# A change to a kernel

A Trainium2 kernel in raw Bass. Each change is traced through the code before it is run; then its result is given, and at the end why.

## The inputs

From the reference program:

~~~python
D_MODEL = 1024
BATCH = 1
SEQ = 256
DEPTH = 2
POOL_WINDOWS = (2, 4, 8, 16)
POOL_GROUPS = len(POOL_WINDOWS)
POOL_GROUP_DIM = D_MODEL // POOL_GROUPS
POOL_WIDTH = POOL_GROUPS * POOL_GROUP_DIM
ATTN_GROUPS = ((128, 1), (512, 4), (2048, 16))
HEADS_PER_GROUP = 4
N_HEADS = HEADS_PER_GROUP * len(ATTN_GROUPS)
HEAD_DIM = D_MODEL // 8
ATTN_WIDTH = N_HEADS * HEAD_DIM
ATTN_OUT = HEADS_PER_GROUP * HEAD_DIM
Q_BLOCK = 64
NEG_INF = -1e30
N_BUCKETS = 32
MAX_DISTANCE = 1024
D_FF = ((8 * D_MODEL // 3 + 255) // 256) * 256
CONV_WIDTH = 3
EPS = 1e-6
SPLITS = [int(s) for s in np.cumsum([POOL_WIDTH, ATTN_WIDTH, ATTN_WIDTH, ATTN_WIDTH, D_MODEL])]
IN_WIDTH = POOL_WIDTH + 3 * ATTN_WIDTH + 2 * D_MODEL
DEPTH_2 = 1
GRID_W = 64
CTX_LEN = 256
HEAD_DIM_2 = D_MODEL // 16
A_HEADS = 4
B_HEADS = 4
C_HEADS = 8
A_WIDTH = A_HEADS * HEAD_DIM_2
B_WIDTH = B_HEADS * HEAD_DIM_2
C_WIDTH = C_HEADS * HEAD_DIM_2
MIX_WIDTH = A_WIDTH + B_WIDTH + C_WIDTH
HGRN_CHUNK = 16
def setup_inputs(seed=0):
    out = dict(first_inputs(seed))
    for name, value in second_inputs(seed + 1).items():
        if name != "x":
            out[name + "_2"] = value
    return out
def setup_inputs(seed=0):
    import zlib
    import numpy as np
    out = dict(_drawn_inputs(seed))
    spreads = {}
    factors = {'pool_scale': 3.872,
     'norm1': 3.139,
     'conv_b': 17.528,
     'rel_bias': 2.947,
     'norm1_gain_2': 7.641,
     'norm2_gain_2': 36.6,
     'b_ada_2': 2.704,
     'hgrn_gn_gain_2': 64.0,
     'rwkv_w_up_2': 32.208,
     'rwkv_a0_2': 8.0,
     'rwkv_kk_scale_2': 64.0,
     'rwkv_k_a_2': 8.0,
     'rwkv_ln_gain_2': 64.0,
     'rwkv_ln_bias_2': 64.0,
     'na_q_gain_2': 64.0,
     'na_k_gain_2': 64.0,
     'na_rpb_2': 64.0,
     'b_router_group_2': 51.848,
     'b_router_expert_2': 64.0,
     'norm2': 5.626,
     'ctx_2': 3.043,
     'c_ctx_2': 4.304,
     'rwkv_w0_2': 8.0}
    for name, (base, spread) in spreads.items():
        noise = np.random.default_rng([zlib.crc32(name.encode()), seed]).standard_normal(out[name].shape)
        drawn = base * np.exp(spread * noise) if base else spread * noise
        out[name] = jnp.asarray(drawn.astype(out[name].dtype))
    for name, factor in factors.items():
        out[name] = (out[name] * factor).astype(out[name].dtype)
    return out
~~~

## The kernel

This version passes the check below. Parts that the changes do not touch are left out, as marked.

~~~python
from contextlib import ExitStack
import numpy as np
import concourse.bass as bass
from concourse import mybir
F32 = mybir.dt.float32
U32 = mybir.dt.uint32
ALU = mybir.AluOpType
ACT = mybir.ActivationFunctionType
AX_X = mybir.AxisListType.X
P = 128
D = 1024
KT = D // P
S = 256
# ... lines 14 to 17 left out
SLOTS, SLOTS_X = 4, 12
BLOCK = 4096
DMA_SCRATCH = 1024
R_SIZE = 36360
# ... lines 22 to 31 left out
FT = FF // P
# ... lines 33 to 40 left out
    jobs = [("x1", j, "dve") for j in range(4)]
# ... lines 42 to 78 left out
def first_blocks():
    blocks = []
    for l in range(DEPTH):
        ahead = {("up", 0): (8 * l, 8 * l + 1), ("up", 3): (8 * l + 2,), ("up", 4): (8 * l + 3,)}
# ... lines 83 to 138 left out
CTX = 256
T2 = S + CTX
# ... lines 141 to 149 left out
QUAD = 4
SLOTS_E = P // QUAD
TURNS = N_EXP // QUAD
TURN_BLOCKS = 3 * QUAD
CH = 64
NCH = T2 // CH
LCH = S // CH
# ... lines 157 to 245 left out
MIXER_STEPS = mixer_steps()
def group_jobs(stage, g):
# ... lines 248 to 259 stand in the diff
    if stage[0] == "M":
        return [("T1", 8 * g + n, "act"), ("XV", 8 * g + n, "act")]
    return [("XU", 8 * g + n, "dve")] if n < 5 else [("XTU", 8 * g + n, "dve")]
def by_halves(c):
    return 4 * (c % 2) + c // 2
def second_plan():
    jobs = [("vec", 0, "dve")]
# ... lines 267 to 321 left out
        at = MIXER_STEPS.index(("near", NA_PARTS * p + 1))
        behind = [job for step, g in MIXER_STEPS[:at] if step == "group" for job in group_jobs(*g)]
        order.insert(max(order.index(job) for job in behind[-1:] + [("ns", 2 * p, "dve")]) + 1, late)
    return order
# ... lines 326 to 332 stand in the diff
        order.insert(order.index(after) + 1, ("wout", j))
    bank, earlier, n = {}, {}, 0
    emptied_at = {job[:2]: at for at, job in enumerate(taken_order())}
    last, taken_at = [None] * 8, [-1] * 8
    tail = False
    for job in order:
        own = 1
        if job == ("mt", 0):
# ... lines 341 to 344 left out
            b = 3
        elif tail and ("y", 0) not in bank:
# ... lines 347 to 360 stand in the diff
    i = np.arange(P)
    blk = (i[:, None] // H2 == i[None, :] // H2).astype(np.float32)
# ... lines 363 to 415 left out
def build(nc, d, out):
    ctx = ExitStack()
    with ctx:
        def sb(name, shape, dt=F32):
            return ctx.enter_context(nc.sbuf_tensor(name, shape, dt))
        def sem(name):
            return ctx.enter_context(nc.semaphore(name))
        def rounded_views(*pieces):
            with ExitStack() as over:
                return [over.enter_context(nc.sbuf_tensor(name, shape, F32R if name[:3] != "gap" else F32))
# ... lines 426 to 428 left out
        wring = sb("wring", [P, SLOTS, BLOCK])
# ... lines 430 to 432 left out
        ident = sb("ident", [P, P])
# ... lines 434 to 451 left out
        R = sb("R", [P, R_SIZE])
        at = [0]
        def part(*shape):
            n = int(np.prod(shape))
            v = R[:, at[0]:at[0] + n]
            at[0] += n
            if len(shape) == 1:
                return v
            names = "abcd"[:len(shape)]
            return v.rearrange(f"p ({' '.join(names)}) -> p {' '.join(names)}", **dict(zip(names, shape)))
# ... lines 462 to 490 left out
        at[0] = logit_at
# ... lines 492 to 500 left out
        ps_p = ctx.enter_context(nc.psum_tensor("ps_p", [P, 1024], F32))
        ps_q = ctx.enter_context(nc.psum_tensor("ps_q", [P, 1024], F32))
        bank = [ps_p[:, 0:512], ps_p[:, 512:1024], ps_q[:, 0:512], ps_q[:, 512:1024]]
        ps_s = ctx.enter_context(nc.psum_tensor("ps_s", [P, 1024], F32))
        ps_t = ctx.enter_context(nc.psum_tensor("ps_t", [P, 1024], F32))
# ... lines 506 to 596 left out
        at[0] = 0
# ... lines 598 to 627 left out
        pB_r, pB_k, pB_v = part(2, S), part(2, T2), part(2, T2)
# ... lines 629 to 672 left out
        ring_at = [2 * BLOCK]
        def ring_part(*shape):
            n = int(np.prod(shape))
            v = wring[:, :, :].rearrange("p s n -> p (s n)")[:, ring_at[0]:ring_at[0] + n]
            ring_at[0] += n
            if len(shape) == 1:
                return v
            names = "abcd"[:len(shape)]
            return v.rearrange(f"p ({' '.join(names)}) -> p {' '.join(names)}", **dict(zip(names, shape)))
        XS, XP = ring_part(2, S), ring_part(2, S)
        Qd, Kd = ring_part(2, 2, S), ring_part(2, 2, S)
        Ksum = ring_part(2, S)
        AT, ATx = ring_part(2, ST, 2, P), ring_part(2, 2, 2, P)
        kcT, hst = ring_part(2, ST, A_W), ring_part(2, 2, P)
        assert ring_at[0] <= SLOTS * BLOCK
        IP, IS = fF[:, :, 0:S], fB[:, :, 0:S]
        ring_at[0] = 2 * BLOCK
# ... lines 690 to 707 stand in the diff
            w.G, w.W2 = w.T1, w.X
            w.ends = w.aa.rearrange("p (c t) -> p c t", t=64)
        assert ring_at[0] >= work_end
        kunit = ring_part(2, T2)
        nPT = ring_part(2, 4, P)
        kk_sq = (ring_part(T2), ring_part(T2))
        assert ring_at[0] <= SLOTS * BLOCK
        at[0] = r_area
        NN = part(4, 2, LCH, 64)
        rh = part(4, S)
# ... lines 718 to 736 stand in the diff
        at[0] = x_area
        yb, ysq, nSA, bo, gg = part(8, 64), part(8, 64), part(4, LCH, 64), part(8), part(8, 64)
        assert at[0] <= r_area
        at[0] = route_area
# ... lines 741 to 748 left out
        earlier, all_ones, sweep_from = moe_c[:, 0:P], moe_c[:, P:2 * P], moe_c[:, 2 * P:]
# ... lines 750 to 754 left out
        at[0] = turn_area
# ... lines 756 to 766 left out
        rpb_dram = nc.dram_tensor("window_bias", (C_HEADS, 7, P), F32, kind="Internal").ap()
# ... lines 768 to 770 left out
        full2, moe_full, moe_used = sem("full2"), sem("moe_full"), sem("moe_used")
        act_emptied2 = sem("act_emptied2")
# ... lines 773 to 780 left out
        dve_emptied2 = sem("dve_emptied2")
# ... lines 782 to 792 left out
        rstage_zero, fk_ready, lev_b = sem("rstage_zero"), sem("fk_ready"), sem("lev_b")
        def bank2(name, j):
# ... lines 795 to 800 stand in the diff
            who, n = EMPTIED2[job]
            eng.wait_ge(act_emptied2 if who == "act" else dve_emptied2, n)
# ... lines 803 to 843 left out
        def _(sp):
# ... lines 845 to 867 left out
            def flat(name, off, n, m):
# ... lines 869 to 871 left out
            def mod_at(part_of, c, ap):
                at_ = (part_of // 2) * P * 512 + (part_of % 2) * 2 * SLOTS_E * 512 + c * 512
# ... lines 874 to 942 left out
            for n, (l, name, j) in enumerate(BLOCKS1):
                if n >= SLOTS:
                    wait_free(n - SLOTS)
                if name == "ada":
                    src = d["w_ada_2"][0].rearrange("(p k) n -> p k n", p=P)[:, 2 * (j % 4):2 * (j % 4) + 2,
# ... lines 948 to 951 left out
                else:
                    src, k = source(l, name, j)
                size = src.shape[2] * k
                dst = wring[:, n % SLOTS, 0:size].rearrange("p (k n) -> p k n", k=k)
                if n == 0:
                    sp.dma_start(dst[:, 0:4, :], src[:, 0:4, :]).then_inc(first_in, 16)
                    dst, src = dst[:, 4:8, :], src[:, 4:8, :]
# ... lines 959 to 995 left out
            for n, (c, width) in enumerate(IN2):
# ... lines 997 to 1007 left out
                if n == 12:
# ... lines 1009 to 1013 left out
                    for q in range(2):
                        for r in range(6):
                            src = bass.AP(tensor=rpb_dram.tensor, offset=(1 - q + r) * P + 1,
# ... lines 1017 to 1027 left out
            def load_pair(sw_, pair, by_k=False):
                for odd in range(2):
                    for b in range(TURN_BLOCKS):
# ... lines 1031 to 1033 left out
                        first = pair * (2 * QUAD) + odd * QUAD
                        sp.wait_ge(moe_used, used_by(sw_, pair, m - SLOTS_X + 1))
                        if which < 2:
                            src = gates_d[which][bass.ds(first + c, 1)].rearrange("u (p k) n -> p u (k n)", p=P)
                            dst = expert_block(m).rearrange("p (u n) -> p u n", u=1)
                        elif by_k and odd and c >= 2:
                            src = gates_d[which][bass.ds(first, QUAD)].rearrange("u (p k) n -> p u k n", p=P)[:, :, c, :]
                            dst = expert_block(m).rearrange("p (u n) -> p u n", u=QUAD)
                        else:
                            src = gates_d[which][bass.ds(first + 2 * (c % 2), 2)].rearrange("u (p k) n -> p u k n", p=P)\
# ... lines 1044 to 1063 left out
        def _(pe):
# ... lines 1065 to 1096 left out
            for l in range(DEPTH):
# ... lines 1098 to 1114 left out
                def split_rows(name, j, xh, xl, tokens_out=False, low_ready=None, x_parts=None):
# ... lines 1116 to 1122 left out
                    last = k_tiles(name) - 1
# ... lines 1124 to 1228 left out
                for i in range(N_DOWN):
                    if l == DEPTH - 1 and i == 3:
                        wait_emptied(pe, l, ("up", FT - 1))
                        pe.wait_ge(vec_in, 16 * N_VEC2_DMA)
                        pe.transpose(bank2("vec", 0)[:, 0:N_VEC2], vrows[0:N_VEC2, :], ident[0:N_VEC2, 0:N_VEC2]).then_inc(full2, 1)
# ... lines 1234 to 1249 left out
            def fill(name, j):
                n = JOB2[(name, j)]
                assert n == done2[0], (name, j, JOBS2[done2[0]])
                done2[0] += 1
                return open_bank(name, j)
# ... lines 1255 to 1298 left out
            def heads64(b, chunks, lhs, rhs, start=True, stop=True, out=None, skip=False):
                for c in chunks:
                    for hd in range(2):
                        q = slice(64 * hd, 64 * hd + 64)
                        o = c if out is None else out(c)
                        mm = pe.matmul(b[q, 64 * o:64 * o + 64], lhs(q, c), rhs(q, c), start=start, stop=stop,
                                       skip_group_check=skip)
                return mm
            def to_parity(b, lhs, rhs):
                for n in range(NCH // 2):
                    for hd in range(2):
                        q = slice(64 * hd, 64 * hd + 64)
                        for par in range(2):
# ... lines 1312 to 1333 stand in the diff
            for j in range(4):
                turn4("xc", j, lambda k, t: ctxb[:, t, k * P:(k + 1) * P])
# ... lines 1336 to 1338 left out
            def level(name, j, parts):
                b = [fill(name, j + par) for par in range(2)]
                for i, (q_of, k_of, pr, ts, tq) in enumerate(parts):
                    for par in range(2):
                        q = slice(64 * par, 64 * par + 64)
                        mm = pe.matmul(b[par][:, i * P:(i + 1) * P], k_of[q, pr, ts * P:(ts + 1) * P],
                                       q_of[q, pr, tq * P:(tq + 1) * P], start=True, stop=True)
                        if i == len(parts) - 1:
                            mm.then_inc(full2, 1)
            idn = lambda q, c: ident[q, q]
# ... lines 1349 to 1354 stand in the diff
                w, x = work[pr], inputs_of(g)
                if stage == "gates":
                    q = slice(64 * dr, 64 * dr + 64)
                    b = fill("wz", g)
                    pe.matmul(b[:, :], wup[q, pr * P:(pr + 1) * P], pB_w[q, :], start=True, stop=True).then_inc(full2, 1)
                    b = fill("az", g)
# ... lines 1361 to 1377 stand in the diff
                    heads64(b, lat, ck_(x.kh), ck_(rg), out=lambda c: c + LCH).then_inc(full2, 1)
                elif stage == "G":
# ... lines 1380 to 1394 stand in the diff
                elif stage == "Psi":
                    wait_emptied2(pe, ("H", g))
# ... lines 1397 to 1403 stand in the diff
                        pe.wait_ge(inverse_begun, g + 1)
                    else:
                        wait_emptied2(pe, ("XU", 8 * g + n - 1))
# ... lines 1407 to 1413 stand in the diff
                    wait_emptied2(pe, ("XV", 8 * g + n))
                    if n < 5:
                        b = fill("XU", 8 * g + n)
                        to_parity(b, hh_(w.XT), hh_(w.T1)).then_inc(full2, 1)
                    else:
                        b = fill("XTU", 8 * g + n)
                        heads64(b, every, hh_(w.T1), hh_(w.XT), out=by_halves).then_inc(full2, 1)
# ... lines 1421 to 1447 left out
            for step, g in MIXER_STEPS:
# ... lines 1449 to 1520 left out
                elif step == "rope":
# ... lines 1522 to 1524 left out
                    src = (cq, cq, ck, ck)[g]
# ... lines 1526 to 1533 left out
                        pe.matmul(b[:, :], ones_blk, kk_sq[pr], start=True, stop=True).then_inc(full2, 1)
                elif step == "vtok":
# ... lines 1536 to 1542 stand in the diff
                    mm.then_inc(full2, 1)
                elif step == "bstart":
                    pe.wait_ge(th_ready, 1)
# ... lines 1546 to 1597 left out
            for i in range(1, 7):
# ... lines 1599 to 1612 left out
                elif i == 4:
                    wait_emptied2(pe, ("mt", 0))
# ... lines 1615 to 1766 left out
        def _(act_eng):
# ... lines 1768 to 1793 left out
            def turned(l, name, n):
                for j in range(4):
                    if (l, name, j) == (0, "x1", 2):
                        first_part(0)
                    wait_full(a, l, (name, j))
                    a.activation(half_tile(j, x_high, name == "x1"), half_bank((name, j), name == "x1"), ACT.Copy).then_inc(x_high_ready, 1)
            for l in range(DEPTH):
# ... lines 1801 to 1857 left out
                for g in range(4):
                    b = bank[JOB[("pool", g)] % 4]
                    wait_full(a, l, ("pool", g))
                    for kk in range(2):
                        k = 2 * g + kk
                        ins = a.activation(x_high[:, k, :], b[:, kk * S:(kk + 1) * S], ACT.Copy,
                                           scale=cols[:, V_PS + k:V_PS + k + 1])
# ... lines 1865 to 1894 left out
                for j in range(11):
# ... lines 1896 to 1898 left out
                    for kk in range(2):
                        f = 2 * j + kk
                        a.activation(act[:, f, :], b[:, kk * S:(kk + 1) * S], ACT.Identity,
                                     scale=cols[:, V_CW + FT + f:V_CW + FT + f + 1],
# ... lines 1903 to 1934 left out
            for j in range(4):
                t, c = j // 2, slice((j % 2) * 512, (j % 2 + 1) * 512)
# ... lines 1937 to 1940 left out
                a.wait_ge(sumsq2, 2 * j + 4)
            a.wait_ge(ms2, 2)
# ... lines 1943 to 1948 stand in the diff
                def rounded(j):
                    a.activation(hT_high[:, 2 * j:2 * j + 2, part_of], hT[:, 2 * j:2 * j + 2, part_of], ACT.Copy).then_inc(hT_ready, 1)
                for j in (0, 2):
                    b = full_bank((name, j))
                    for kk_ in range(2):
                        k = 2 * j + kk_
                        ins = a.activation(hT[:, k, part_of], b[:, kk_ * S:(kk_ + 1) * S], ACT.Identity,
                                           scale=mulT[:, c, k:k + 1], bias=mod_col(c, 0, k))
                    ins.then_inc(hT_act, 1)
                    a.wait_ge(hT_act, (first + j) // 2 + 1)
                    rounded(j)
                    a.wait_ge(hT_dve, (first + j) // 2 + 1)
# ... lines 1961 to 1968 stand in the diff
                        b = b.rearrange("p (c s) -> p c s", c=split)
                a.activation(dst, b, func, scale=scale).then_inc(act_emptied2, 1)
# ... lines 1971 to 1999 left out
            def near(i):
# ... lines 2001 to 2007 left out
                elif part_of == 4:
                    a.wait_ge(nexp_done, 2 * p + 2)
                    a.wait_ge(nsum_turned, p + 1)
                    for hd in range(2):
                        a.activation(nL[:, hd, :], nL[:, hd, :], ACT.Copy, scale=st[:, o + 4 + hd:o + 5 + hd]).then_inc(nprob_ready, 1)
# ... lines 2013 to 2017 left out
            def exponentials(g, second):
                x = inputs_of(g)
                a.wait_ge(exp_in, 2 * g + 1 + second)
                if second:
                    a.activation(x.kap, x.kap, ACT.Exp, scale=-DECAY).then_inc(exp_out, 1)
                else:
# ... lines 2024 to 2027 left out
                    a.activation(x.dend, x.cc[:, (CH - 1 if g < 2 else 0)::CH], ACT.Exp, scale=-DECAY).then_inc(exp_out, 1)
            def group_step(stage, g):
                dr, pr = g // 2, g % 2
                w = work[pr]
                if stage == "gates":
                    x = inputs_of(g)
                    for name, dst, vec in (("wz", x.sw, "rwkv_w0_2"), ("az", x.aa, "rwkv_a0_2")):
                        c = VEC2[vec][0] + g
                        b = full_bank((name, g))
                        a.activation(dst, b, ACT.Sigmoid, bias=cols2[:, c:c + 1]).then_inc(act_emptied2, 1)
                    if g == 3:
                        wait_emptied2(a, ("b", 7))
                        a.activation(pB_g, pB_g, ACT.Sigmoid).then_inc(th_ready, 1)
# ... lines 2041 to 2055 stand in the diff
                elif stage[0] == "M":
                    take(("T1", 8 * g + int(stage[-1])), w.T1[:, :, :])
                    take(("XV", 8 * g + int(stage[-1])), w.XT[:, :, :])
            for step, g in MIXER_STEPS:
# ... lines 2060 to 2069 left out
                elif step == "level" and LEVELS[g] >= COPY_FROM:
                    n = LEVELS[g]
                    for j in range(4):
                        dr, par = j // 2, j % 2
                        if dr == 0:
                            wait_emptied2(a, ("lev", 4 * (g - 1) + 2 + par))
# ... lines 2076 to 2098 left out
                elif step == "knorm":
                    a.wait_ge(kn_ready, 1)
                    a.activation(kk_sq[0], kk_sq[0], ACT.Sqrt)
# ... lines 2102 to 2108 stand in the diff
                    a.activation(pB_w, pB_w, ACT.Tanh).then_inc(th_ready, 1)
                elif step == "near":
# ... lines 2111 to 2138 left out
            for t in range(ST):
                a.activation(xs[:, t, :].rearrange("p (k q) -> p k q", k=KT), h[:, t, :].rearrange("p (q k) -> p k q", k=KT),
                             ACT.Copy, scale=st[:, 30 + t:31 + t]).then_inc(xs3_ready, 1)
# ... lines 2142 to 2146 left out
            def expert_turn(sw_, pair, odd):
                m0 = odd * TURN_BLOCKS
                a.wait_ge(moe_full, turn(sw_, pair, odd, 1, 8))
                for i in range(4):
                    ins = a.activation(xg[:, i, :], banks8[0][:, i * P:(i + 1) * P], ACT.Identity,
                                       scale=mulT[:, 2, i:i + 1], bias=mod2[:, 0, i:i + 1])
# ... lines 2153 to 2166 left out
        def _(v):
# ... lines 2168 to 2183 left out
            def second_vectors():
                wait_full2(v, ("vec", 0))
                v.tensor_copy(cols2, bank2("vec", 0)[:, 0:N_VEC2]).then_inc(dve_emptied2, 1)
# ... lines 2187 to 2250 left out
            def turned(l, name, n):
                for j in range(4):
                    if (l, name, j) == (0, "x1", 2):
                        first_part(0)
                    v.wait_ge(x_high_ready, 4 * (2 * l + n) + j + 1)
                    v.tensor_tensor(half_tile(j, x_low, name == "x1"), half_bank((name, j), name == "x1"),
                                    half_tile(j, x_high, name == "x1").bitcast(F32), ALU.subtract).then_inc(x_low_ready, 1)
                    if j:
                        v.wait_ge(x_low_ready, 4 * (2 * l + n) + j)
                        v.nop().then_inc(dve_emptied, 1)
                v.wait_ge(x_low_ready, 4 * (2 * l + n) + 4)
                v.nop().then_inc(dve_emptied, 1)
# ... lines 2263 to 2447 left out
            def x2_evac(name, c, first):
# ... lines 2449 to 2456 left out
                for j in range(4):
                    v.wait_ge(hT_ready, first + j + 1)
                    v.tensor_tensor(hT_low[:, 2 * j:2 * j + 2, part_of], hT[:, 2 * j:2 * j + 2, part_of],
                                    hT_high[:, 2 * j:2 * j + 2, part_of].bitcast(F32), ALU.subtract).then_inc(dve_emptied2, 1)
# ... lines 2461 to 2474 left out
            def shift(j):
# ... lines 2476 to 2488 left out
                ins.then_inc(dve_emptied2, 1)
            def level_f(n):
# ... lines 2491 to 2496 left out
                if n <= len(LEVELS):
# ... lines 2498 to 2500 left out
                    for r in range(2):
                        shape = [P, S // (2 * bw), bw]
# ... lines 2503 to 2507 left out
            def near_logits(p, hd):
# ... lines 2509 to 2517 left out
                v.tensor_scalar(L[:, S:T2], b[:, S:T2], H2 ** -0.5, None, ALU.mult).then_inc(dve_emptied2, 1)
# ... lines 2519 to 2521 left out
            def near(i):
# ... lines 2523 to 2525 left out
                if part_of == 1 and p:
                    b = full_bank(("no", p - 1))
                    t = (p - 1) % 2
                    v.tensor_copy(mixT[:, 4 + (p - 1) // 2, t * P:(t + 1) * P], b[:, 0:P]).then_inc(dve_emptied2, 1)
# ... lines 2530 to 2535 left out
            def merge(n, dr):
                return rw_merge[:, 6 * dr + n:6 * dr + n + 1, :].broadcast_to([P, NCH, 64])
            def merge4(n, dr):
                return rw_merge[:, 6 * dr + n:6 * dr + n + 1, :].unsqueeze(1).broadcast_to([P, 2, NCH // 2, 64])
            def mask4(m, dr):
                return rw_mask[:, 2 * dr + m:2 * dr + m + 1, :].unsqueeze(1).broadcast_to([P, 2, NCH // 2, 64])
            def b3(job):
# ... lines 2543 to 2551 stand in the diff
                if piece == 0:
                    wait_emptied2(v, ("az", g))
                    rm = reset[:, dr, :]
                    if dr == 0:
                        v.tensor_tensor_scan(x.cc, rm, x.sw, 0.0, ALU.mult, ALU.add).then_inc(exp_in, 1)
                    else:
                        v.tensor_tensor_scan(x.cc[:, ::-1], rm[:, ::-1], x.sw[:, ::-1], 0.0, ALU.mult, ALU.add)\
                            .then_inc(exp_in, 1)
                    v.wait_ge(exp_in, 2 * g + 1)
                elif piece == 1:
                    v.tensor_tensor(x.kap, x.cc, x.sw, ALU.subtract).then_inc(exp_in, 1)
# ... lines 2563 to 2566 left out
                elif piece == 3:
                    if dr == 0:
                        chain(v.tensor_copy(ksum[:, pr, :], x.tmp1[:, 0:S]))
                    else:
                        chain(v.tensor_tensor(ksum[:, pr, :], ksum[:, pr, :], x.tmp1[:, 0:S], ALU.add))
                    chain(v.tensor_tensor(x.kh, x.tmp1, x.alp, ALU.mult))
                    chain(v.tensor_tensor(x.alp, x.aa, x.alp, ALU.mult))
                elif piece == 4:
                    chain(v.tensor_tensor(rh[:, g, :], pB_r[:, pr, :], x.tmp2[:, 0:S], ALU.mult))
# ... lines 2576 to 2582 stand in the diff
                w = work[pr]
# ... lines 2584 to 2602 stand in the diff
                if step == "proj" and g[0] == "b":
                    shift(g[1])
                elif step == "split":
                    low_in2(g)
                elif step == "carry_in":
# ... lines 2608 to 2619 left out
                    v.tensor_tensor(Kd[:, 0, :, :], kF[:, :, S:T2], XS[:, :, :], ALU.mult).then_inc(kc_ready, 1)
                    v.tensor_tensor(Kd[:, 1, :, :], kB[:, :, S:T2], XP[:, :, :], ALU.mult).then_inc(kc_ready, 1)
# ... lines 2622 to 2626 left out
                elif step == "carry":
                    wait_full2(v, ("kcT", 1))
                    level_f(0)
                    for j in range(2):
                        b = full_bank(("hs", j))
                        v.tensor_tensor(hst[:, j, :, :], b[:, 0:A_W].rearrange("p (r m) -> p r m", r=2),
                                        ones_blk.unsqueeze(1).broadcast_to([P, 2, P]), ALU.mult).then_inc(dve_emptied2, 1)
                elif step == "diag":
                    for par in range(2):
                        b = full_bank(("diag", par))
                        v.tensor_copy(at3[par], b.rearrange("p (h s) -> p h s", h=4)).then_inc(dve_emptied2, 1)
                    wait_emptied2(v, ("diag", 1))
                elif step == "level":
                    level_f(g + 1)
                    for j in range(4 if LEVELS[g] < COPY_FROM else 0):
                        dr, par = j // 2, j % 2
# ... lines 2643 to 2645 left out
                        v.copy_predicated(at3[par], hg_mask[:, 2 * g + dr:2 * g + dr + 1, :].broadcast_to([P, 4, P]),
                                          b.rearrange("p (h s) -> p h s", h=4)).then_inc(dve_emptied2, 1)
# ... lines 2648 to 2660 left out
                elif step == "qsum":
                    for j, dst in enumerate((nst[0:8, 0, :], nst[0:8, 1:3, :].rearrange("p a s -> p (a s)"))):
                        b = full_bank(("qs", j))
                        v.tensor_scalar(dst, b[0:8, 0:S * (j + 1)], 1.0 / 64, EPS, ALU.mult, ALU.add).then_inc(dve_emptied2, 1)
# ... lines 2665 to 2673 left out
                elif step == "qnorm":
                    for j in (2 * g, 2 * g + 1):
                        x = cq[:, 2 * j:2 * j + 2, :].rearrange("p a s -> p (a s)") if j < 2 else ck[:, j - 2, :]
                        v.scalar_tensor_tensor(x, x, col("na_q_gain_2" if j < 2 else "na_k_gain_2", 0), full_bank(("qn", j)),
                                               ALU.mult, ALU.mult).then_inc(dve_emptied2, 1)
# ... lines 2679 to 2991 left out
~~~

## The check

Each version is built for the chip and then run in the instruction-level simulator with its race detector on. The run must end, and the outputs must be finite and agree with the reference within bounds. A version can fail by a data race, a semaphore race, a deadlock, NaN or inf, wrong values, a read of memory that it has not written, or a refusal by the build. The simulator fills memory that was never written with NaN and refuses most reads of bytes that still belong to an earlier tile.

## Change 1, to the kernel above

~~~diff
--- before.py
+++ after.py
@@ -248,12 +248,12 @@
     if stage == "gates":
         return [("wz", g, "act"), ("az", g, "act")]
     if stage == "products":
-        return [("LT", g, "act"), ("L1", g, "act"), ("tk", g, "act"), ("ta", g, "act"), ("tkk", g, "act"),
-                ("M2T", g, "dve"), ("NN", g, "dve")]
+        return [("LT", g, "act"), ("L1", g, "act"), ("ta", g, "act"), ("M2T", g, "dve"), ("tkk", g, "act"), ("tk", g, "act"),
+                ("NN", g, "dve")]
     if stage == "G":
-        return [("W2", g, "act"), ("G", g, "act")]
+        return [("W2", g, "act")]
     if stage == "H":
-        return [("HN", g, "act"), ("H", g, "act"), ("PH", g, "dve")]
+        return [("G", g, "act"), ("H", g, "act"), ("HN", g, "act"), ("PH", g, "dve")]
     if stage == "Psi":
         return [("PS", g, "act"), ("GT", g, "act")]
     n = int(stage[-1])
@@ -326,7 +326,9 @@
 for _name, _j, _e in taken_order():
     _count[_e] += 1
     EMPTIED2[(_name, _j)] = (_e, _count[_e])
-QUADS = ("vt", "ta", "tkk", "LT", "L1", "M2T", "T1", "XV", "XU", "W2", "G", "H", "PH", "PS")
+QUADS = ("ta", "tkk", "LT", "L1", "M2T", "T1", "XU", "W2", "G", "H", "PH", "PS")
+BESIDE = {"LT": "ta", "M2T": "tkk", "G": "H"}
+PLACE = {"LT": 0, "ta": 1, "M2T": 0, "tkk": 1, "H": 0, "G": 1}
 def second_banks():
     order = [job[:2] for job in EMPTIED_ORDER if job[0] != "wout"]
     for j, after in enumerate((("st", 4), ("st", 5), ("st", 6), ("y", 0))):
@@ -347,14 +349,19 @@
             b, n = n % 3, n + 1
         elif tail:
             b, n = n % 4, n + 1
+        elif job[0] in BESIDE.values():
+            lead = next((name, job[1]) for name, other in BESIDE.items() if other == job[0])
+            bank[job], earlier[job] = bank[lead], []
+            continue
         elif job[0] in QUADS:
             own, b = 2, min(range(0, 8, 2), key=lambda i: max(taken_at[i], taken_at[i + 1]))
         else:
             b = min(range(8), key=lambda i: taken_at[i])
         bank[job] = b
-        earlier[job] = [last[i] for i in range(b, b + own) if last[i]]
+        earlier[job] = [before for i in range(b, b + own) for before in last[i] or ()]
+        jobs = (job, (BESIDE[job[0]], job[1])) if job[0] in BESIDE else (job,)
         for i in range(b, b + own):
-            last[i], taken_at[i] = job, emptied_at[job]
+            last[i], taken_at[i] = jobs, max(emptied_at[x] for x in jobs)
     return bank, earlier
 BANK2, EARLIER2 = second_banks()
 def second_constants():
@@ -690,18 +697,29 @@
         nsq, nrot = ring_part(4, T2), ring_part(4, S)
         ring_at[0] = 3 * BLOCK
         nst = ring_part(3, S)
+        ring_flat = wring[:, :, :].rearrange("p s n -> p (s n)")
+        R_flat = R[:, :]
+        def side_by_side(flat, first, second):
+            apart = second - first
+            start = min(first, flat.shape[1] - 2 * apart)
+            return lambda q, o: flat[q, start:start + 2 * apart].rearrange("p (a x) -> p a x", a=2)\
+                [:, :, first - start + o:first - start + o + 64]
         work_end = ring_at[0]
         work = [Area(), Area()]
         for i, w in enumerate(work):
             ring_at[0] = 2 * i * BLOCK
-            w.sw, w.aa, w.cc, w.tmp1, w.tmp2 = ring_part(T2), ring_part(T2), ring_part(T2), ring_part(T2), ring_part(T2)
-            w.kap, w.alp, w.kh = ring_part(T2), ring_part(T2), ring_part(T2)
+            w.sw, w.kap, w.cc, w.tmp1, w.tmp2 = ring_part(T2), ring_part(T2), ring_part(T2), ring_part(T2), ring_part(T2)
+            w.aa, w.alp, w.kh = ring_part(T2), ring_part(T2), ring_part(T2)
+            w.kap_ends = side_by_side(ring_flat, 2 * i * BLOCK + T2, 2 * i * BLOCK + 5 * T2)
             w.dend = st[:, 40 + 8 * i:48 + 8 * i]
         ring_at[0] = BLOCK
         for w in work:
-            w.LT, w.alpt, w.kht, w.mt = ring_part(NCH, 64), ring_part(NCH, 64), ring_part(NCH, 64), ring_part(T2)
+            w.LT, w.alpt, w.kht = ring_part(NCH, 64), ring_part(NCH, 64), ring_part(NCH, 64)
+            w.mt_at = ring_at[0]
+            w.mt = ring_part(T2)
         ring_at[0] = 3 * BLOCK
         for w in work:
+            w.W2_kapt = side_by_side(ring_flat, w.mt_at, ring_at[0])
             w.kapt = ring_part(NCH, 64)
             w.X, w.XT, w.T1, w.M2T, w.Hfull = (x.rearrange("p (c t) -> p c t", t=64)
                                                for x in (w.mt, w.cc, w.tmp2, w.sw, w.tmp1))
@@ -718,19 +736,25 @@
         ksum = part(2, S)
         GT = part(4, LCH, 64)
         vtk = part(2, NCH, 64)
-        PhiT, Psi = part(4, NCH, 64), part(4, NCH, 64)
+        PhiT = part(4, NCH, 64)
+        Psi_at = at[0]
+        Psi = part(4, NCH, 64)
         states = part(NCH, 4, 64)
         assert at[0] <= n_area
         at[0] = R_SIZE - BLOCK
         ahead = [Area(), Area()]
         w = ahead[0]
-        w.sw, w.aa, w.cc, w.tmp1, w.kap, w.kh, w.alp = part(T2), part(T2), part(T2), part(T2), part(T2), part(T2), part(T2)
+        w.sw, w.kap, w.cc, w.tmp1, w.aa, w.kh, w.alp = part(T2), part(T2), part(T2), part(T2), part(T2), part(T2), part(T2)
+        w.kap_ends = side_by_side(R_flat, R_SIZE - BLOCK + T2, R_SIZE - BLOCK + 4 * T2)
         w.tmp2, w.dend = part(S), st[:, 32:40]
         w = ahead[1]
         w.tmp2, w.dend = part(S), st[:, 0:8]
         assert at[0] <= R_SIZE
         w.sw, w.aa, w.cc, w.tmp1 = (states[:, 2 * i:2 * i + 2, :, :].rearrange("p a g t -> p (a g t)") for i in range(4))
         w.kap, w.kh, w.alp = (x.rearrange("p c t -> p (c t)") for x in (Psi[:, 2, :, :], Psi[:, 3, :, :], PhiT[:, 2, :, :]))
+        w.kap_ends = side_by_side(R_flat, Psi_at + 2 * T2, Psi_at + 4 * T2 + T2)
+        for w in ahead:
+            w.ends = w.aa.rearrange("p (c t) -> p c t", t=64)
         def inputs_of(g):
             return (work if g < 2 else ahead)[g % 2]
         y_add = pB_w.rearrange("p (c t) -> p c t", t=64)
@@ -795,6 +819,11 @@
             return banks8[BANK2[(name, j)]]
         def pair2(name, j):
             return (ps_p, ps_q, ps_s, ps_t)[BANK2[(name, j)] // 2].rearrange("p (b n) -> p b n", b=2)[:, :, 0:256]
+        def both2(name, j):
+            b = (ps_p, ps_q, ps_s, ps_t)[BANK2[(name, j)] // 2]
+            return b[:, :].rearrange("p (b n w t) -> p b n w t", b=2, n=NCH // 2, w=2)
+        def place2(name, j):
+            return both2(name, j)[:, :, :, PLACE[name], :]
         def wait_full2(eng, job):
             eng.wait_ge(full2, JOB2[job] + 1)
         def wait_emptied2(eng, job):
@@ -1312,22 +1341,26 @@
                             mm = pe.matmul(b[64 * par:64 * par + 64, hd, 64 * n:64 * n + 64], lhs(q, 2 * n + par), rhs(q, 2 * n + par),
                                            start=True, stop=True)
                 return mm
+            def two_to_parity(b, lhs, rhs, at_):
+                for n in range(NCH // 2):
+                    for hd in range(2):
+                        q = slice(64 * hd, 64 * hd + 64)
+                        for par in range(2):
+                            mm = pe.matmul(b[64 * par:64 * par + 64, hd, n, :, :], lhs(q, 2 * n + par), rhs(q, 64 * at_(2 * n + par)),
+                                           start=True, stop=True)
+                return mm
+            def turned(b, src, n_pairs):
+                for n in range(n_pairs):
+                    mm = pe.transpose(b[:, n * P:(n + 1) * P], src(n), ident[:, :])
+                return mm
             def to_heads(b, *terms):
                 for n in range(NCH // 2):
                     for i, (lhs, rhs) in enumerate(terms):
                         for par in range(2):
                             q = slice(64 * par, 64 * par + 64)
                             for hd in range(2):
-                                mm = pe.matmul(b[64 * hd:64 * hd + 64, par, 64 * n:64 * n + 64], lhs[q, 4 * hd + n, :], rhs[q, 4 * hd + n, :],
+                                mm = pe.matmul(b[64 * hd:64 * hd + 64, par, 64 * n:64 * n + 64], lhs[q, 2 * n + hd, :], rhs[q, 2 * n + hd, :],
                                                start=i == 0, stop=i == len(terms) - 1)
-                return mm
-            def turned_to_heads(b, src):
-                for n in range(NCH // 2):
-                    for par in range(2):
-                        q = slice(64 * par, 64 * par + 64)
-                        for hd in range(2):
-                            mm = pe.matmul(b[64 * hd:64 * hd + 64, par, 64 * n:64 * n + 64], src[q, 4 * hd + n, :], ident[q, q],
-                                           start=True, stop=True)
                 return mm
             wait_emptied(pe, DEPTH - 1, ("down", 3))
             pe.wait_ge(ctx_ready, 2)
@@ -1349,6 +1382,7 @@
             ck_ = lambda v: lambda q, c: v[q, 64 * c:64 * c + 64]
             cc_ = lambda v: lambda q, c: v[q, c, :]
             hh_ = lambda v: lambda q, c: v[q, by_halves(c), :]
+            by_pair = lambda v, n: v[:, 2 * n:2 * n + 2, :].rearrange("p h t -> p (h t)")
             every, lat = range(NCH), range(LCH)
             def group_step(stage, g):
                 dr, pr = g // 2, g % 2
@@ -1361,17 +1395,18 @@
                     pe.matmul(b[:, :], aup[q, pr * P:(pr + 1) * P], pB_a[q, :], start=True, stop=True).then_inc(full2, 1)
                 elif stage == "products":
                     pe.wait_ge(group_ready, g + 1)
-                    b = fill("LT", g)
-                    to_parity(b, ck_(x.alp), ck_(x.kap)).then_inc(full2, 1)
+                    fill("LT", g)
+                    two_to_parity(both2("LT", g), ck_(x.alp), x.kap_ends, lambda c: c).then_inc(full2, 1)
                     b = fill("L1", g)
-                    to_parity(b, ck_(x.kap), ck_(x.alp)).then_inc(full2, 1)
+                    mm = to_parity(b, ck_(x.kap), ck_(x.alp))
+                    fill("ta", g)
+                    mm.then_inc(full2, 2)
+                    fill("M2T", g)
+                    mm = two_to_parity(both2("M2T", g), ck_(x.kh), x.kap_ends, lambda c: c)
+                    fill("tkk", g)
+                    mm.then_inc(full2, 2)
                     b = fill("tk", g)
                     heads64(b, every, ck_(x.kap), idn, out=by_halves).then_inc(full2, 1)
-                    for name, src in (("ta", x.alp), ("tkk", x.kh)):
-                        b = fill(name, g)
-                        to_parity(b, ck_(src), cc_(w.ends)).then_inc(full2, 1)
-                    b = fill("M2T", g)
-                    to_parity(b, ck_(x.kh), ck_(x.kap)).then_inc(full2, 1)
                     b = fill("NN", g)
                     rg = rh[:, g, :]
                     heads64(b, lat, ck_(x.alp), ck_(rg))
@@ -1380,15 +1415,15 @@
                     wait_emptied2(pe, ("M2T", g))
                     b = fill("W2", g)
                     to_heads(b, (w.M2T, vtk[:, pr, :, :])).then_inc(full2, 1)
-                    wait_emptied2(pe, ("XTU", 8 * g + 5))
-                    b = fill("G", g)
-                    to_parity(b, hh_(w.XT), hh_(w.kapt)).then_inc(full2, 1)
                 elif stage == "H":
                     wait_emptied2(pe, ("W2", g))
+                    wait_emptied2(pe, ("XTU", 8 * g + 5))
+                    fill("G", g)
+                    mm = two_to_parity(both2("G", g), hh_(w.XT), w.W2_kapt, by_halves)
+                    fill("H", g)
+                    mm.then_inc(full2, 2)
                     b = fill("HN", g)
                     heads64(b, lat, hh_(w.XT), hh_(w.W2)).then_inc(full2, 1)
-                    b = fill("H", g)
-                    to_parity(b, hh_(w.XT), hh_(w.W2)).then_inc(full2, 1)
                     wait_emptied2(pe, ("G", g))
                     b = fill("PH", g)
                     to_heads(b, (w.G, w.alpt)).then_inc(full2, 1)
@@ -1397,7 +1432,7 @@
                     b = fill("PS", g)
                     to_heads(b, (w.kht, vtk[:, pr, :, :]), (w.alpt, w.Hfull)).then_inc(full2, 1)
                     b = fill("GT", g)
-                    heads64(b, lat, hh_(w.kapt), hh_(w.XT)).then_inc(full2, 1)
+                    turned(b, lambda n: by_pair(w.G, n), LCH // 2).then_inc(full2, 1)
                 elif stage[0] == "M":
                     n = int(stage[-1])
                     if n == 1:
@@ -1407,7 +1442,7 @@
                     b = fill("T1", 8 * g + n)
                     to_heads(b, (w.LT, w.X)).then_inc(full2, 1)
                     b = fill("XV", 8 * g + n)
-                    turned_to_heads(b, w.X).then_inc(full2, 1)
+                    turned(b, lambda m: by_pair(w.X, m), NCH // 2).then_inc(full2, 1)
                 else:
                     n = int(stage[-1])
                     wait_emptied2(pe, ("T1", 8 * g + n))
@@ -1536,7 +1571,7 @@
                     wait_emptied2(pe, ("b", 6))
                     for pr in range(2):
                         b = fill("vt", pr)
-                        to_parity(b, lambda q, c: pB_v[q, pr, 64 * c:64 * c + 64], idn).then_inc(full2, 1)
+                        turned(b, lambda n: pB_v[:, pr, n * P:(n + 1) * P], NCH // 2).then_inc(full2, 1)
                     b = fill("vh", 0)
                     for pr in range(2):
                         mm = heads64(b, lat, lambda q, c: pB_v[q, pr, 64 * c:64 * c + 64], idn, out=lambda c: LCH * pr + c)
@@ -1943,6 +1978,8 @@
             a.activation(st[:, 20:24], st[:, 16:20], ACT.Sqrt).then_inc(rms2, 1)
             def full_bank(job):
                 wait_full2(a, job)
+                if job[0] in PLACE:
+                    return place2(*job)
                 return pair2(*job) if job[0] in QUADS else bank2(*job)
             def x2_evac(name, c, first):
                 part_of = slice(0, S) if c == 0 else slice(S, T2)
@@ -1961,8 +1998,15 @@
                     rounded(j + 1)
             def take(job, dst, func=ACT.Copy, scale=1.0, n=512, split=None):
                 b = full_bank(job)
-                if job[0] in QUADS:
+                if job[0] in PLACE:
+                    dst = dst.rearrange("p (n b) t -> p b n t", b=2)
+                elif job[0] == "L1":
+                    dst, b = dst.rearrange("p (n b) t -> p b n t", b=2), b.rearrange("p b (n t) -> p b n t", t=64)
+                elif job[0] in QUADS:
                     dst = dst.rearrange("p (b n) t -> p b (n t)", b=2)
+                elif job[0] == "XV":
+                    dst = dst.rearrange("p (b n) t -> p n b t", b=2)
+                    b = b.rearrange("p (n b t) -> p n b t", n=NCH // 2, b=2)
                 else:
                     b = b[:, 0:n]
                     if split:
@@ -2041,15 +2085,15 @@
                 elif stage == "products":
                     take(("LT", g), w.LT[:, :, :], scale=-1.0)
                     take(("L1", g), w.X[:, :, :], scale=-1.0)
-                    take(("tk", g), w.kapt[:, :, :], split=NCH)
                     take(("ta", g), w.alpt[:, :, :])
                     take(("tkk", g), w.kht[:, :, :])
+                    take(("tk", g), w.kapt[:, :, :], split=NCH)
                 elif stage == "G":
-                    take(("W2", g), w.W2[:, :, :], split=NCH)
-                    take(("G", g), w.G[:, :, :], split=NCH)
+                    take(("W2", g), w.W2[:, :, :])
                 elif stage == "H":
+                    take(("G", g), w.G[:, :, :])
+                    take(("H", g), w.Hfull[:, :, :], scale=-1.0)
                     take(("HN", g), Hn[:, g, :, :], n=S, scale=-1.0, split=LCH)
-                    take(("H", g), w.Hfull[:, :, :], scale=-1.0)
                 elif stage == "Psi":
                     take(("PS", g), Psi[:, g, :, :], split=NCH)
                     take(("GT", g), GT[:, g, :, :], n=S, split=LCH)
@@ -2102,7 +2146,7 @@
                     a.activation(kk_sq[1], kk_sq[1], ACT.Sqrt).then_inc(kroot_ready, 1)
                 elif step == "vtok":
                     for pr in range(2):
-                        take(("vt", pr), vtk[:, pr, :, :])
+                        take(("vt", pr), vtk[:, pr, :, :], split=NCH)
                     take(("vh", 0), vtkh.rearrange("p r c t -> p (r c t)"))
                 elif step == "tanh":
                     wait_emptied2(a, ("b", 3))
@@ -2543,9 +2587,13 @@
                 return full_bank(job).rearrange("p (c t) -> p c t", t=64)
             def b4(job):
                 wait_full2(v, job)
+                if job[0] in PLACE:
+                    return place2(*job)
                 return pair2(*job).rearrange("p b (n t) -> p b n t", t=64)
             def h4(x):
                 return x.rearrange("p (b n) t -> p b n t", b=2)
+            def n4(x):
+                return x.rearrange("p (n b) t -> p b n t", b=2)
             idb = id64.unsqueeze(1).broadcast_to([P, NCH, 64])
             def prepare(g, piece):
                 dr, pr, x = g // 2, g % 2, inputs_of(g)
@@ -2576,7 +2624,7 @@
                     v.wait_ge(exp_out, 2 * g + 2)
                     chain(v.tensor_tensor(x.kap, x.kap, kunit[:, pr, :], ALU.mult))
                 else:
-                    v.tensor_tensor(work[pr].ends, idb, x.dend.unsqueeze(2).broadcast_to([P, NCH, 64]), ALU.mult)\
+                    v.tensor_tensor(x.ends, idb, x.dend.unsqueeze(2).broadcast_to([P, NCH, 64]), ALU.mult)\
                         .then_inc(group_ready, 1)
             def group_step(stage, g):
                 dr, pr = g // 2, g % 2
@@ -2584,19 +2632,19 @@
                 if stage == "products":
                     wait_emptied2(v, ("L1", g))
                     v.copy_predicated(w.X[:, :, :], merge(0, 1 - dr), idb).then_inc(inverse_begun, 1)
-                    v.tensor_tensor(h4(w.M2T), b4(("M2T", g)), mask4(0, dr), ALU.mult).then_inc(dve_emptied2, 1)
+                    v.tensor_tensor(n4(w.M2T), b4(("M2T", g)), mask4(0, dr), ALU.mult).then_inc(dve_emptied2, 1)
                     if g == 0:
                         v.wait_ge(nbias_ready, 1)
                     v.tensor_tensor(NN[:, g, :, :, :].rearrange("p a c t -> p (a c) t"), b3(("NN", g)), mask(1, dr), ALU.mult)\
                         .then_inc(dve_emptied2, 1)
                 elif stage == "H":
-                    v.tensor_tensor(h4(PhiT[:, g, :, :]), w.ends.rearrange("p (n b) t -> p b n t", b=2), b4(("PH", g)), ALU.subtract)\
+                    v.tensor_tensor(h4(PhiT[:, g, :, :]), inputs_of(g).ends.rearrange("p (n b) t -> p b n t", b=2), b4(("PH", g)), ALU.subtract)\
                         .then_inc(dve_emptied2, 1)
                     wait_emptied2(v, ("PH", g))
                 elif stage[0] == "X":
                     n = int(stage[-1])
                     if n < 5:
-                        v.copy_predicated(h4(w.X), merge4(n, 1 - dr), b4(("XU", 8 * g + n))).then_inc(dve_emptied2, 1)
+                        v.copy_predicated(n4(w.X), merge4(n, 1 - dr), b4(("XU", 8 * g + n))).then_inc(dve_emptied2, 1)
                     else:
                         v.copy_predicated(w.XT[:, :, :], merge(n, dr), b3(("XTU", 8 * g + n))).then_inc(dve_emptied2, 1)
             for step, g in MIXER_STEPS:
~~~

### Trace

1. Hunks in order.
   - `group_jobs`: products become LT, L1, ta, M2T, tkk, tk, NN. G keeps W2 only. H becomes G, H, HN, PH.
   - `QUADS` loses vt and XV. `BESIDE`/`PLACE` put LT+ta, M2T+tkk and H+G in one bank pair. `second_banks` keeps tuples in `last`.
   - Areas: `kap` and `aa` swap places, and `kap_ends`, `W2_kapt` and `ahead[*].ends` are new.
   - `both2`/`place2` are PSUM views.
   - PE: `two_to_parity` and `turned` are new, `to_heads` indexes `2 * n + hd`, and `full2` gets increments of 2.
   - ACT and DVE: `take`, `full_bank`, `b4` and `n4` follow the new layouts.

2. Does the fill order match the asserted job order? PE products fill LT, L1, ta, M2T, tkk, tk, NN, which is the list. H fills G, H, HN, PH, also the list. ACT takes LT, L1, ta, tkk, tk and then G, H, HN, the act subsequence of each list. DVE takes M2T, NN, PH. `EMPTIED2` counts per engine therefore stay aligned.

3. `full2` values: let LT be job J. LT's last matmul gives J+1. L1's last matmul gives +2, so J+3 covers L1 (J+2) and ta (J+3). M2T's matmuls give +2, reaching J+5 for M2T and tkk, then tk J+6 and NN J+7. ta's data came from LT's earlier matmuls, and the Trainium skill states that matmuls complete in program order, so J+3 covers it. G and H behave the same.

   An increment of 2 sits beside the skill overview's "compute semaphores by 1". Nothing printed shows a builder check on it, so a small risk remains.

4. Bank bookkeeping: LT chooses a pair, and `last[i]` becomes `(LT, ta)` with `taken_at` their later emptying. ta hits `continue` with `earlier` empty. The next job in those banks flattens `last[i]` and waits for both readers. The lead precedes its partner in each list (LT/ta, M2T/tkk, G/H), so `bank[lead]` exists. PE waits only on jobs already taken in order, which makes no cycle.

5. `kap_ends` addresses, with T2 = 512. `work[i]`: kap is the second piece (+512) and aa the sixth (+2560); `apart` is 2048. Starts are 512 and 8704, both below 16384-4096. `ahead[0]`: kap +512, aa fifth at +2048, `apart` 1536; the start R_SIZE-3584 is below R_SIZE-3072, so the view ends at R_SIZE-512. `ahead[1]`: kap is `Psi[:, 2]`, at Psi_at+1024; aa is `states[:, 2:4]`, at Psi_at+2048+512. All match the arguments.

6. `W2_kapt`: for i=0, mt_at is 4096+1536 = 5632 and kapt 12288, `apart` 6656, start min(5632, 3072) = 3072, offset 2560. The second half lands at 3072+6656+2560 = 12288. For i=1: 7680 and 12800, `apart` 5120, start 6144, offset 1536, second 12800. `w.W2` is `w.X`, which is `w.mt`, so the bytes are the named ones.

7. Layouts. `two_to_parity` writes `[64 par, hd, n, 2, 64]`, 128 contiguous columns in bank hd; four n fill 512, one bank exactly. w=0 is kap (LT, M2T) or W2 (H), and w=1 is ends (ta, tkk) or kapt (G), agreeing with `PLACE`. Evacuation through `(n b) t` stores index 2n+hd. `to_heads` reads 2n+hd for LT, X, M2T, vtk, G, alpt, kht and Hfull.

   L1 goes through its own branch to 2n+hd, XU through `n4`, and vt by transposition of `pB_v[:, pr, n*P:...]`, whose columns are n*128+hd*64+d, hence 2n+hd with `split=NCH`.

8. XV: the transpose of `X[:, 2n:2n+2]` puts rows at (hd, t) and columns at n*128+par*64+s; `take` maps these to 4*par+n, the `by_halves` order that XT, T1, kapt and W2 use. GT: transposing G pair n gives column n*128+par*64+i, chunk 2n+par. n=0,1 cover LCH=4 chunks, 256 columns. G is XTᵀ·kapt, so its transpose is the old kaptᵀ·XT. All values check.

9. Waits that moved: H now has `wait_emptied2(pe, ("XTU", 8 * g + 5))` and the W2 wait before the joint matmul, so both halves of the moving operand are written. PH waits for G; Psi waits for H, which ACT empties after G, covering GT's read of `w.G`. `group_ready` is raised by the `ends` instruction and PE waits for it before LT, so the earlier read of ends is closed.

10. Do ends survive until PH? In `ahead[1]` they lie in `states`, chunks 2 and 3, and in `ahead[0]` in the R tail. aa is last read in piece 3, before ends are written. The writers of `states` are left out; states feeds the later sweep, and no printed line writes there early. The old write into `work[pr].ends` for g of 2 or 3 is gone.

11. Row tiles: in `two_to_parity` hd selects both the row tile and the bank; in `to_heads` par does. Two row tiles never write one bank there. Transposes use all rows.

12. Can two engines meet in one bank? LT/ta and G/H are read by ACT alone. M2T is read by DVE and tkk by ACT, at interleaved columns of one bank pair, both released by the same +2. After L1, DVE runs a `copy_predicated` and then M2T; ACT runs ta and then tkk, and no printed wait separates them. The skill's PSUM page says that such read-read meetings collide on silicon. As data accesses they are two reads of disjoint columns, with no writer until both are emptied. The check runs in a simulator, and no printed line shows that it objects to two reads, so this remains the main risk.

13. Operands: PSUM views are read with unit inner steps and at most three free dims, fp32 throughout; DVE M2T has one PSUM input; the transposes are 128×128 against `ident[:, :]`.

14. Weighing: layouts, counts and addresses close. The riskiest new access is tkk beside M2T, whose reuse is closed by `earlier[job] = [before for i in range(b, b + own) for before in last[i] or ()]`. The read-read bank meeting stays open. The forecast is a pass, with a bank conflict as the likeliest alternative.

Verdict before the run: it passes the check (chance of passing: 66 in 100).

### Result

The version failed with a data race.

~~~text
PsumBankConflict: PSUM bank conflict (core 0): DVE READ(ps_p) and the earlier Activation READ(ps_p) both use PSUM bank 0, partitions 0-31, and nothing orders them: the earlier instruction is Activation instruction #537 and engine DVE is only synchronized with Activation instructions through #535.
Prior Instruction I-13612 : ACT Activation wait:S[full2]>=96 out=[dt.float32@wring_set+5120:[[16384, 128], [64, 2], [128, 4], [1, 64]]] in=[dt.float32@ps_p_set+64:[[1024, 128], [128, 8], [1, 64]], 0, 1, 0] func=ActivationFunctionType.Copy  update:S[act_emptied2]++1
Current Instruction I-15599 : DVE TensorTensor wait:S[full2]>=95 out=[dt.float32@wring_set:[[16384, 128], [64, 2], [128, 4], [1, 64]]] in=[dt.float32@ps_p_set:[[1024, 128], [128, 8], [1, 64]], dt.float32@R_set+2288:[[36360, 128], [0, 2], [0, 4], [1, 64]]] op=AluOpType.mult  update:S[dve_emptied2]++1
~~~

## Trying a fix

Step 12 found this fault. Activation #537 is tkk (full2 96, writing kht at 5120), the DVE reader is M2T (full2 95), both in ps_p; DVE's wait for L1 reaches only #535. One read must wait for the other; M2T after tkk keeps the shared pair.

~~~diff
--- before.py
+++ after.py
@@ -2633,4 +2633,5 @@
                     wait_emptied2(v, ("L1", g))
                     v.copy_predicated(w.X[:, :, :], merge(0, 1 - dr), idb).then_inc(inverse_begun, 1)
+                    wait_emptied2(v, ("tkk", g))
                     v.tensor_tensor(n4(w.M2T), b4(("M2T", g)), mask4(0, dr), ALU.mult).then_inc(dve_emptied2, 1)
                     if g == 0:
~~~

The added wait covers #537, so DVE opens the pair only after the Activation read has completed. ACT takes LT, L1, ta and tkk without a printed wait on this M2T, and PE fills tkk before anything waits for M2T, so no cycle appears. LT/ta and G/H are read by ACT alone. The remaining risk is a second fault hidden so far, likely in the longer life of ends within states or the tail of R, whose other users are left out. Chance of passing: 82 in 100.

The patched version passed the check.

The pass confirms that the added wait removes the reported conflict and that nothing hidden behind it fails; the patched version was not run on a chip. The feared fault over ends in `states` or the tail of `R`, a guess at left-out lines, did not appear. The patch cures the fault and keeps the shared pair. It gives up the overlap of DVE's M2T, and of NN behind it, with ACT's tkk. The other shared pairs need no mending.

## Why change 1 failed

The deciding rule is in the PSUM page of the Trainium skill and in the message: two engines may not touch one bank and quadrant at once, reads included. A chip would be harmed whenever the reads overlap: the page measured ScalarE-read with VectorE-read raising the collision on 20/20 executes, with wrong data. This kernel on a chip: not run.

In the earlier kernel M2T and tkk were separate `QUADS` jobs, and a reused bank had to wait for its earlier reader.

The trace in hindsight. Step 12 found the exact pair, then set it aside because "no printed line shows that it objects to two reads". That was an assumption about the checker. The result counts a PSUM bank conflict as a data race. Disjoint columns do not help there. The printed order L1, ta, tkk on ACT, against a DVE that waits on ACT only for L1 in this stage, was enough to forecast a data race.

Step 14 is right that `earlier[job]` closes the reuse of the banks: that list makes a later PE fill wait for both readers. It orders nothing between them, and step 14 forecast a pass although it left that meeting open.

Step 3 left a risk over `full2` increments of 2. The patched version keeps `mm.then_inc(full2, 2)` and passes, so the check does not object to it. It also keeps `kap_ends`, `W2_kapt` and the 128-column layout unchanged, and the pass agrees with the addresses recounted in steps 5 to 7.

To carry over. When a change packs two results into one PSUM bank on the same 32-partition quadrants, check whether different engines empty them, and find a wait that orders those reads. Disjoint columns and the absence of a writer do not make the pair safe.
